# A change to a kernel

A Trainium2 kernel in Tile. Each change is traced through the code before it is run; then its result is given, and at the end why.

## The inputs

From the reference program:

~~~python
D_MODEL = 1024
BATCH = 1
SEQ = 1024
DEPTH = 1
D_MIX = 2 * D_MODEL
D_POOL = D_MIX // 2
D_MLSTM = D_MIX - D_POOL
POOL_WINDOWS = (2, 4, 8, 16)
N_POOL_GROUPS = len(POOL_WINDOWS)
POOL_GROUP_DIM = D_POOL // N_POOL_GROUPS
N_HEADS = 4
HEAD_DIM = D_MLSTM // N_HEADS
QKV_BLOCK = 4
N_QKV_BLOCKS = D_MLSTM // QKV_BLOCK
CONV_WIDTH = 5
CHUNK = 128
N_DIRS = 2
EPS = 1e-6
NEG_INF = -1e30
D_MIX_2 = D_MODEL
HEAD_DIM_2 = 64
W_A = D_MIX_2 // 4
W_B = D_MIX_2 // 4
W_C = D_MIX_2 - W_A - W_B
N_HEADS_A = W_A // HEAD_DIM_2
N_Q_HEADS = W_C // HEAD_DIM_2
GQA_GROUP = 4
N_KV_HEADS = N_Q_HEADS // GQA_GROUP
KV_W = N_KV_HEADS * HEAD_DIM_2
CONV_WIDTH_2 = 31
CONV_PAD = CONV_WIDTH_2 // 2
WINDOW = 128
BLOCK = 128
N_BUCKETS = 32
MAX_DISTANCE = 128
LN_EPS = 1e-5
NEG_INF_2 = -1e30
DEEPNORM_ALPHA = (2 * DEPTH) ** 0.25
DEEPNORM_BETA = (8 * DEPTH) ** -0.25
SPLITS = (W_A, W_A, W_A,
          W_B, W_B, W_B,
          W_C, KV_W, KV_W, W_C)
_drawn_inputs = setup_inputs
def setup_inputs(seed=0):
    out = dict(first_inputs(seed))
    for name, value in second_inputs(seed + 1).items():
        if name != "x":
            out[name + "_2"] = value
    return out
def setup_inputs(seed=0):
    import zlib
    import numpy as np
    out = dict(_drawn_inputs(seed))
    spreads = {}
    factors = {'conv_b': 3.953,
     'ln_in_b_2': 2.77,
     'gmlp_ln_g_2': 8.0,
     'gmlp_ln_b_2': 53.043,
     'b_spatial_2': 6.273,
     'conv_b_2': 8.0,
     'conv_ln_g_2': 8.0,
     'conv_ln_b_2': 39.963,
     'attn_sink_2': 64.0,
     'rel_bias_2': 5.475,
     'post_ln_b_2': 2.737}
    for name, (base, spread) in spreads.items():
        noise = np.random.default_rng([zlib.crc32(name.encode()), seed]).standard_normal(out[name].shape)
        drawn = base * np.exp(spread * noise) if base else spread * noise
        out[name] = __import__('jax').numpy.asarray(drawn.astype(out[name].dtype))
    for name, factor in factors.items():
        out[name] = (out[name] * factor).astype(out[name].dtype)
    return out
~~~

## The kernel

This version passes the check below. Parts that the changes do not touch are left out, as marked.

~~~python
import math
from contextlib import ExitStack
import numpy as np
import concourse.bass as bass
import concourse.tile as tile
from concourse import mybir
F32 = mybir.dt.float32
F32R = mybir.dt.float32r
BF16 = mybir.dt.bfloat16
AF = mybir.ActivationFunctionType
ALU = mybir.AluOpType
DRAM = bass.MemoryType.DRAM
PSUM = bass.MemoryType.PSUM
P = 128
S = 1024
NJ = S // P
D = 1024
KD = D // P
NH = 4
HD = 256
WINDOWS = (2, 4, 8, 16)
NB = 64 // 2
EPS = 1e-6
LN_EPS = 1e-5
BIG = 1e30
ALPHA = 2.0 ** 0.25
GELU_C = math.sqrt(2.0 / math.pi)
V_GIN, V_PSC, V_CB, V_MHW, V_SKIP, V_CW = 0, 8, 16, 24, 32, 40
V_CW2, V_CB2, V_CLG, V_CLB, V_EDGE = 80, 142, 144, 146, 148
NV = 208
class Net:
    def __init__(self, tc, a, out, dbg=None):
        self.tc, self.nc, self.a, self.out, self.dbg = tc, tc.nc, a, out, dbg or {}
        self.uid = 0
        self.pb = {"b": 4, "pj": 4}
    def name(self, s):
        self.uid += 1
        return f"{s}_{self.uid}"
    def pool(self, stack, name, side="left", bufs=1):
        return stack.enter_context(
            self.tc.tile_pool(name=name, bufs=bufs, side=side, reuse_waits="tile")
        )
    def t(self, pool, shape, tag, dt=F32, bufs=None):
        return pool.tile(shape, dt, tag=tag, name=self.name(tag), bufs=bufs)
    def bank(self, tag="b"):
        return self.ps.tile([P, 512], F32, tag=tag, name=self.name(tag), bufs=self.pb[tag])
    def load(self, dst, src):
        self.nc.sync.dma_start(dst, src)
    def split(self, src, hi, lo, lo_eng):
        self.nc.scalar.activation(hi, src, AF.Copy)
        lo_eng.tensor_tensor(lo, src, hi.bitcast(F32), ALU.subtract)
    def mm(self, *args, **kw):
        self.nc.tensor.matmul(*args, **kw)
    def tr(self, out, in_, n=P):
        self.nc.tensor.transpose(out, in_, self.ident[:n, :n])
    def slot(self, dt=F32):
        return self.t(self.ws, [P, KD, P], "w", dt)
    def weight(self, src, lo_eng=None):
        raw = self.slot()
        self.load(raw[:], src)
        hi = self.slot(F32R)
        lo = self.slot(F32R)
        self.split(raw[:], hi[:], lo[:], lo_eng or self.nc.gpsimd)
        return hi, lo
    def half_t(self, b, wts, xhi, xlo, h):
        whi, wlo = wts
        sl = slice(h * 512, (h + 1) * 512)
        n = 0
        for w, x in ((whi, xhi), (whi, xlo), (wlo, xhi)):
            for k in range(KD):
                self.mm(b[:], w[:, k, :], x[:, k, sl], start=n == 0, stop=n == 3 * KD - 1)
                n += 1
    def proj_t(self, src, xhi, xlo, lo_eng=None):
        wts = self.weight(src, lo_eng)
        banks = [self.bank("pj"), self.bank("pj")]
        for h in range(2):
            self.half_t(banks[h], wts, xhi, xlo, h)
        return banks
    def proj_t2(self, srcs, xhi, xlo):
        wts = [self.weight(x) for x in srcs]
        banks = [[self.bank("pj"), self.bank("pj")] for _ in srcs]
        for h in range(2):
            for b, w in zip(banks, wts):
                self.half_t(b[h], w, xhi, xlo, h)
        return banks
    def rsqrt(self, out, in_, n):
        self.nc.gpsimd.tensor_tensor(
            out, in_, self.mhalf[:, 0:1].to_broadcast([P, n]), ALU.pow
        )
    def setup(self, stack):
        nc, a = self.nc, self.a
        c = self.pool(stack, "const")
        self.ps = stack.enter_context(self.tc.tile_pool(name="ps", bufs=3, space=PSUM))
        self.dram = stack.enter_context(
            self.tc.tile_pool(name="dram", bufs=1, space=DRAM)
        )
        self.cst = self.t(c, [P, 3 * P], "cst")
        self.ident = self.cst[:, 0:P]
        self.mask = [self.cst[:, P : 2 * P], self.cst[:, 2 * P : 3 * P]]
        self.vec = self.t(c, [P, NV], "vec")
        self.mhalf = self.t(c, [P, 1], "mhalf")
        self.hvec = self.t(c, [P, V_EDGE], "hvec")
        d = self.dram
        self.d_h = d.tile([S, D], F32, name="d_h")
        self.d_x2 = d.tile([S, D], F32, name="d_x2")
        self.d_q = d.tile([KD, P, S], F32, name="d_q")
        self.d_qq = d.tile([4, P, S], F32, name="d_qq")
        self.d_v = d.tile([NJ, P, D], F32, name="d_v")
        self.d_c = d.tile([NJ, P, D], F32, name="d_c")
        self.d_wz = d.tile([KD, P, S], F32, name="d_wz")
        self.d_sk = d.tile([KD, P, S], F32, name="d_sk")
        self.d_m = d.tile([2, NJ, NH, P], F32, name="d_m")
        self.d_w = d.tile([2, NJ, NH, P], F32, name="d_w")
        self.d_dc = d.tile([2, NH, NJ], F32, name="d_dc")
        self.d_bias = d.tile([8, P, 512], F32, name="d_bias")
    def consts(self):
        nc, a = self.nc, self.a
        nc.vector.memset(self.mhalf[:], -0.5)
        self.load(self.cst[:], a["consts"])
        self.load(self.vec[:], a["vec"])
        nc.vector.tensor_scalar(self.hvec[:], self.vec[:, 0:V_EDGE], 0.5, None, ALU.mult)
# ... lines 122 to 169 left out
    def zgate(self, banks, out):
        nc = self.nc
        for h in range(2):
            sl = slice(h * 512, h * 512 + 512)
            nc.scalar.activation(out[:, sl], banks[h][:], AF.Tanh, scale=0.5)
            nc.vector.scalar_tensor_tensor(
                out[:, sl], out[:, sl], 1.0, banks[h][:], ALU.add, ALU.mult
            )
    def pool_branch(self, uhi, ulo, yhi, ylo):
        nc, a = self.nc, self.a
        PADL = 8
# ... lines 181 to 232 left out
            def zproj(g):
                zz = []
                for i in range(2):
                    banks = self.proj_t(a["w_in"][8 + 2 * g + i], uhi, ulo)
                    z = self.t(p, [P, S], "z", bufs=3)
                    self.zgate(banks, z)
                    zz.append(z)
                return zz
# ... lines 241 to 300 left out
    def mx_branch(self, uhi, ulo, cT, sts, gacc):
        nc, a = self.nc, self.a
        with ExitStack() as st:
# ... lines 304 to 307 left out
            def fold(i):
# ... lines 309 to 315 left out
                A = self.t(p, [P, P], "A", bufs=2)
# ... lines 317 to 344 left out
            def post(i, um, A, rc, rv):
                c = cT[:, i, :]
                for which, src, r, dst in ((0, um[:, 2 : S + 2], rv, self.d_v), (1, c, rc, self.d_c)):
                    stg = self.t(p, [P, NJ, P], "stg", bufs=4)
                    for j0 in range(0, NJ, 3):
# ... lines 350 to 355 left out
                        if which == 0:
                            nc.scalar.activation(stg[:, j0 : j0 + nj, :], b3[:, :, 0:P], AF.Copy)
                        else:
                            nc.vector.tensor_copy(stg[:, j0 : j0 + nj, :], b3[:, :, 0:P])
                        ga = gacc[:, j0 : j0 + nj, :]
                        if i == 0 and which == 0:
                            nc.vector.tensor_copy(ga, b3[:, :, P:144])
                        else:
                            nc.vector.tensor_tensor(ga, ga, b3[:, :, P:144], ALU.add)
                    self.load(dst[:, :, i * P : (i + 1) * P].rearrange("j p c -> p j c"), stg[:])
# ... lines 366 to 418 left out
    def gates(self, gacc, gsm):
        nc, a = self.nc, self.a
        R = 36
        DR = (slice(0, 4), slice(32, 36))
        with ExitStack() as st:
# ... lines 424 to 426 left out
            def rows(tag):
                return self.t(p, [R, NJ, P], tag)
# ... lines 429 to 455 left out
            def flat(x, d):
                v = x[DR[d]].rearrange("r j t -> r (j t)")
                return v if d == 0 else v[:, ::-1]
            for d in range(2):
                nc.vector.tensor_tensor_scan(flat(b, d), flat(mk, d), flat(rf, d), 0.0, ALU.mult, ALU.add)
# ... lines 461 to 470 left out
            for d in range(2):
                rev = slice(None, None, 1 if d == 0 else -1)
                nc.vector.tensor_tensor_scan(
                    mn[DR[d], rev], cm[DR[d], rev, ends[d]], b[DR[d], rev, ends[d]], 0.0, ALU.max, ALU.add
# ... lines 475 to 530 left out
    def ln_head_t(self, p, hs, sts, free, j):
        nc = self.nc
        tk = slice(j * P, (j + 1) * P)
        def fetch(src):
            if len(free) < 2:
                t = self.t(p, [P, KD, P], "rw", bufs=2)
                parts = [t[:, 0:4, :], t[:, 4:8, :]]
            else:
                parts = [sts[:, free.pop(0), :, :] for _ in range(2)]
            for q, x in enumerate(parts):
                self.load(x, src[4 * q : 4 * q + 4, :, tk].rearrange("k p t -> p k t"))
            return [x.rearrange("p k t -> p (k t)") for x in parts]
# ... lines 543 to 551 left out
    def mlstm(self, hs, sts, om):
        nc = self.nc
        with ExitStack() as st:
# ... lines 555 to 559 left out
            C = {}
# ... lines 561 to 563 left out
            def prep(step, d):
                j = step if d == 0 else NJ - 1 - step
                tk = slice(j * P, (j + 1) * P)
                rc = d * 4
# ... lines 568 to 607 left out
            def core(step, d, vt, pt, cn, qt):
                j = step if d == 0 else NJ - 1 - step
                rc = d * 4
                for h in range(NH):
# ... lines 612 to 623 left out
                    if step < NJ // 2:
                        nc.scalar.activation(hsl, b[:, 0:HD], AF.Copy, scale=den[:])
                    else:
                        nc.vector.scalar_tensor_tensor(hsl, b[:, 0:HD], den[:], hsl, ALU.mult, ALU.add)
                    if step == NJ - 1:
                        continue
                    x = (d * NH + h) * NJ + j
                    for k in range(2):
# ... lines 632 to 634 left out
                        if step == 0:
                            nc.scalar.activation(C[d, h][:, k, :], sb[:, 0 : HD + 2], AF.Copy)
                        else:
                            nc.vector.scalar_tensor_tensor(
                                C[d, h][:, k, :],
# ... lines 640 to 671 left out
    def ln_stats(self, p, x):
        nc = self.nc
        st6 = self.t(p, [P, 2, 6], "ls6", bufs=2)
        mv = self.t(p, [P, 2], "lmv", bufs=2)
        for q in range(2):
            nc.vector.bn_stats(st6[:, q, :], x[:, q * 512 : (q + 1) * 512])
        nc.vector.bn_aggr(mv[:], st6[:].rearrange("p a b -> p (a b)"))
        return mv
    def ln_apply(self, x, mu, rs, g, b):
        nc = self.nc
        nc.vector.scalar_tensor_tensor(x, x, mu, g, ALU.subtract, ALU.mult)
        nc.vector.scalar_tensor_tensor(x, x, rs, b, ALU.mult, ALU.add)
    def bcast_row(self, pool, r, tag):
        t = self.t(pool, [P, D], tag)
        self.load(t[:], self.a["rows"][r : r + 1, :].to_broadcast([P, D]))
        return t
    def background(self, gen):
        self.bg = gen
    def tick(self, n=None):
        while self.bg is not None and (n is None or n > 0):
            try:
                next(self.bg)
            except StopIteration:
                self.bg = None
            if n is not None:
                n -= 1
# ... lines 698 to 700 left out
        def conv():
            for i in range(2):
                cw = V_CW2 + 31 * i
                nc.vector.tensor_scalar(
                    acc[:, i, :], yps[i][:, 0:S], self.hvec[:, cw : cw + 1], self.vec[:, V_CB2 + i : V_CB2 + i + 1], ALU.mult, ALU.add
                )
                yield
                for k in range(1, 31):
                    nc.vector.scalar_tensor_tensor(
                        acc[:, i, :], yps[i][:, k : k + S], self.hvec[:, cw + k : cw + k + 1], acc[:, i, :], ALU.mult, ALU.add
                    )
                    yield
# ... lines 713 to 766 left out
    def gelu2(self, p, out, z):
        nc = self.nc
        n = z.shape[-1]
        t1 = self.t(p, [P, 512], "g1", bufs=3)[:, 0:n]
        nc.scalar.activation(t1, z, AF.Square)
        nc.vector.tensor_scalar(t1, t1, 0.044715, 1.0, ALU.mult, ALU.add)
        nc.vector.tensor_tensor(t1, t1, z, ALU.mult)
        nc.scalar.activation(t1, t1, AF.Tanh, scale=GELU_C)
        nc.vector.scalar_tensor_tensor(out, t1, 1.0, z, ALU.add, ALU.mult)
# ... lines 776 to 850 left out
    def kv_proj(self, xhi, xlo, kh, kl, vn):
        nc, a = self.nc, self.a
        banks = self.proj_t(a["w_in_2"][4], xhi, xlo)
        for flip in range(2):
            for h in range(2):
                sl = slice(h * 512, h * 512 + 512)
                for kv in range(2):
                    r = slice(kv * 64, kv * 64 + 64)
                    o = slice(64 - kv * 64, 128 - kv * 64) if flip else r
                    nc.scalar.activation(kh[o, kv, sl], banks[h][r, :], AF.Copy)
            for h in range(2):
                sl = slice(h * 512, h * 512 + 512)
                for kv in range(2):
                    r = slice(kv * 64, kv * 64 + 64)
                    o = slice(64 - kv * 64, 128 - kv * 64) if flip else r
                    nc.vector.tensor_tensor(kl[o, kv, sl], banks[h][r, :], kh[o if flip else r, kv, sl].bitcast(F32), ALU.subtract)
        self.tick(6)
        vT = self.slot()
# ... lines 869 to 874 left out
    def v_back(self, vT, vn):
        nc = self.nc
        for q in range(2):
            b = self.bank()
            for n in range(4):
                self.tr(b[:, n * P : (n + 1) * P], vT[:, 4 * q + n, :])
            b4 = b[:].rearrange("p (n g e) -> p n g e", n=4, g=2)
            hi, lo = vn[:, 4 * q : 4 * q + 4, :, 0:64], vn[:, 4 * q : 4 * q + 4, :, 64:128]
            nc.scalar.activation(hi, b4, AF.Copy)
            nc.vector.tensor_tensor(lo, b4, hi.bitcast(F32), ALU.subtract)
    def q_proj(self, i, xhi, xlo):
        nc, a = self.nc, self.a
        banks = self.proj_t(a["w_in_2"][i], xhi, xlo)
        qT = self.slot()
        for h in range(2):
            nc.scalar.activation(
                qT[:, 4 * h : 4 * h + 4, :],
                banks[h][:].rearrange("p (k t) -> p k t", t=P),
                AF.Copy,
                scale=0.125,
            )
        self.load(self.d_qq[i], qT[:].rearrange("p k t -> p (k t)"))
    def att_prep(self, p, n):
        nc = self.nc
        tq = slice(n * P, (n + 1) * P)
        ql = self.slot()[:, 0:4, :]
        self.load(ql, self.d_qq[:, :, tq].rearrange("i p t -> p i t"))
        qe = self.t(p, [P, 4, P], "qe", F32R, bufs=2)
        qo = self.t(p, [P, 4, P], "qo", F32R, bufs=2)
        lo, up = slice(0, 64), slice(64, 128)
        nc.scalar.activation(qe[lo], ql[lo], AF.Copy)
        nc.scalar.activation(qo[up], ql[up], AF.Copy)
        nc.vector.tensor_tensor(qe[up], ql[lo], qe[lo].bitcast(F32), ALU.subtract)
        nc.vector.tensor_tensor(qo[lo], ql[up], qo[up].bitcast(F32), ALU.subtract)
        small = [self.t(p, [P, 8], t, bufs=3) for t in ("mx", "sm", "nm", "es", "rd")]
        k0 = max(n - 1, 0) * P
        k1 = min(n + 2, NJ) * P
        return n, qe, qo, k0, k1 - k0, k0 - (n - 1) * P, small
    def att_scores(self, p, st, g, bias, sink, kh, kl):
        nc = self.nc
        n, qe, qo, k0, nk, bo, (mx, sm, nm, es, rd) = st
        gs = slice(4 * g, 4 * g + 4)
        sc = []
        for h in range(4 * g, 4 * g + 4):
            b = self.bank()
            q, hr = (qe, slice(0, 64)) if h % 2 == 0 else (qo, slice(64, 128))
            self.mm(b[:, 0:nk], q[:, h // 2, :], kh[:, g, k0 : k0 + nk], start=True, stop=False)
            self.mm(b[:, 0:nk], q[hr, h // 2, :], kl[hr, g, k0 : k0 + nk], start=False, stop=True)
            s = self.t(p, [P, 384], "s", bufs=8)
            nc.vector.tensor_tensor_reduce(
                out=s[:, 0:nk],
                in0=b[:, 0:nk],
                in1=bias[:, h, bo : bo + nk],
                scale=1.0,
                scalar=-BIG,
                op0=ALU.add,
                op1=ALU.max,
                accum_out=mx[:, h : h + 1],
            )
            sc.append(s)
        nc.vector.tensor_tensor(mx[:, gs], mx[:, gs], sink[:, gs], ALU.max)
        nc.vector.tensor_scalar(nm[:, gs], mx[:, gs], -1.0, None, ALU.mult)
        nc.vector.tensor_tensor(es[:, gs], sink[:, gs], mx[:, gs], ALU.subtract)
        nc.scalar.activation(es[:, gs], es[:, gs], AF.Exp)
        for i, s in enumerate(sc):
            h = 4 * g + i
            nc.scalar.activation(
                s[:, 0:nk], s[:, 0:nk], AF.Exp, bias=nm[:, h : h + 1], accum_out=sm[:, h : h + 1]
            )
        return sc
    def att_norm(self, st, g, sc):
        nc = self.nc
        n, qe, qo, k0, nk, bo, (mx, sm, nm, es, rd) = st
        gs = slice(4 * g, 4 * g + 4)
        nc.vector.tensor_tensor(rd[:, gs], sm[:, gs], es[:, gs], ALU.add)
        nc.vector.reciprocal(rd[:, gs], rd[:, gs])
        for i, s in enumerate(sc):
            h = 4 * g + i
            nc.gpsimd.tensor_scalar(s[:, 0:nk], s[:, 0:nk], rd[:, h : h + 1], 0.5, ALU.mult, ALU.mult)
    def att_tr(self, p, st, g, sc):
        nc = self.nc
        nk = st[4]
        nb = nk // P
        ph = self.t(p, [P, 3, 4, P], "ph", F32R)
        pl = self.t(p, [P, 3, 4, P], "pl", F32R)
        for i, s in enumerate(sc):
            b = self.bank()
            for q in range(nb):
                self.tr(b[:, q * P : (q + 1) * P], s[:, q * P : (q + 1) * P])
            b3 = b[:, 0:nk].rearrange("p (q t) -> p q t", t=P)
            o = (i % 2) * 2 + i // 2
            nc.scalar.activation(ph[:, 0:nb, o, :], b3, AF.Copy)
            nc.vector.tensor_tensor(pl[:, 0:nb, o, :], b3, ph[:, 0:nb, o, :].bitcast(F32), ALU.subtract)
        return ph, pl
    def att_pv(self, st, g, sc, ph, pl, vn, y2):
        nc = self.nc
        n, qe, qo, k0, nk, bo, small = st
        nb = nk // P
        ob = self.bank("pj")
        m = 0
        for x in (ph, pl):
            for q in range(nb):
                self.mm(ob[:], vn[:, k0 // P + q, g, :], x[:, q, :, :], start=m == 0, stop=m == 2 * nb - 1)
                m += 1
        t = sc[-1]
        lo, up = slice(0, 64), slice(64, 128)
        for o, i, c in ((lo, up, 0), (up, lo, 256)):
            nc.scalar.activation(t[o, 0:256], ob[i, c : c + 256], AF.Copy)
            nc.vector.tensor_tensor(t[o, 0:256], ob[o, c : c + 256], t[o, 0:256], ALU.add)
        y = y2[:, 4 + 2 * g : 6 + 2 * g, n * P : (n + 1) * P]
        nc.gpsimd.tensor_tensor(y, y, t[:, 0:256].rearrange("p (a t) -> p a t", t=P), ALU.mult)
    def att_start(self, p, kh, kl):
        a = self.a
        bias = self.t(p, [P, 8, 384], "bias")
        d = self.d_bias[:]
        self.load(
            bias[:], bass.AP(tensor=d.tensor, offset=d.offset + 127, ap=[[511, P], [P * 512, 8], [1, 384]])
        )
        sink = self.t(p, [P, 8], "sink")
        self.load(sink[:], a["sink"][None, :].to_broadcast([P, 8]))
        return bias, sink, kh, kl
    def att_out(self, p1, common, vn, y2, xhi, xlo, xst):
        nc, a = self.nc, self.a
        with ExitStack() as st:
            p = self.pool(st, "att")
            def scores(b, g):
                return self.att_scores(p, b, g, *common)
            gates = {}
            ws = {}
            def tiles(pool, c, kh):
                ws[c, kh] = [self.t(pool, [P, 4, 512], f"f{x}{c}{kh}", F32R) for x in ("hi", "lo")]
            def convert(c, kh, q, eng):
                raw = self.slot()[:].rearrange("p (m k) c -> p m k c", m=2)
                m = 4 * c + 2 * q
                self.load(raw, a["w_out_2"][m : m + 2, :, 4 * kh : 4 * kh + 4, :].rearrange("m p k c -> p m k c"))
                hi, lo = (x[:, :, q * 256 : q * 256 + 256].rearrange("p k (m c) -> p m k c", c=P) for x in ws[c, kh])
                self.split(raw, hi, lo, eng)
            def gate(i, h):
                if h == 0:
                    gates[i] = self.weight(a["w_in_2"][6 + i]), [self.bank("pj"), self.bank("pj")]
                w, banks = gates[i]
                self.half_t(banks[h], w, xhi, xlo, h)
                if h:
                    self.zgate(banks, y2[:, 4 + i, :])
            blk = [self.att_prep(p1, 0)]
            live = {}
            def unit(u):
                if u < 2 * NJ:
                    n, g = divmod(u, 2)
                    live[u] = blk[n], g, scores(blk[n], g)
                    if g == 0 and n + 1 < NJ:
                        blk.append(self.att_prep(p1, n + 1))
            def stage(u, first=None, second=None):
                if u - 1 in live:
                    pt = self.att_tr(p, *live[u - 1])
                if u in live:
                    self.att_norm(*live[u])
                if first:
                    first()
                if u - 1 in live:
                    self.att_pv(*live.pop(u - 1), *pt, vn, y2)
                unit(u + 1)
                if second:
                    second()
            unit(0)
            gate(0, 0)
            gate(0, 1)
            stage(0, lambda: gate(1, 0), lambda: gate(1, 1))
            stage(1, lambda: gate(2, 0), lambda: gate(2, 1))
            tiles(self.pool(st, "w2a"), 0, 0)
            for q in range(2):
                convert(0, 0, q, nc.gpsimd)
            stage(2, lambda: (gate(3, 0), gate(3, 1)))
            xst.close()
            r = self.pool(st, "w2", side="right")
            for c, kh in ((0, 1), (1, 0), (1, 1)):
                tiles(r, c, kh)
            for q in range(2):
                convert(0, 1, q, nc.vector)
            pg, pb = self.bcast_row(r, 3, "row3"), self.bcast_row(r, 4, "row4")
            def start(j):
                yh, yl = self.slot(F32R), self.slot(F32R)
                self.split(y2[:, :, j * P : (j + 1) * P], yh[:], yl[:], nc.gpsimd)
                x = self.t(r, [P, D], "x2l", bufs=2)
                self.load(x[:], self.d_x2[j * P : (j + 1) * P, :])
                return yh, yl, x
            def part(c, kh, yh, yl, x):
                if kh == 0:
                    gates[c] = self.bank("pj")
                b = gates[c]
                hi, lo = ws[c, kh]
                n = 12 * kh
                for yy, w in ((yh, hi), (yh, lo), (yl, hi)):
                    for k in range(4):
                        self.mm(b[:], yy[:, 4 * kh + k, :], w[:, k, :], start=n == 0, stop=n == 3 * KD - 1)
                        n += 1
                if kh:
                    sl = slice(c * 512, c * 512 + 512)
                    nc.vector.scalar_tensor_tensor(x[:, sl], x[:, sl], ALPHA, b[:], ALU.mult, ALU.add)
            def finish(j, x):
                mv = self.ln_stats(r, x)
                ve = self.t(r, [P, 1], "lve", bufs=2)
                rs = self.t(r, [P, 1], "lrs", bufs=2)
                nc.vector.tensor_scalar(ve[:], mv[:, 1:2], LN_EPS, None, ALU.add)
                self.rsqrt(rs[:], ve[:], 1)
                for c in range(2):
                    sl = slice(c * 512, c * 512 + 512)
                    self.ln_apply(x[:, sl], mv[:, 0:1], rs[:], pg[:, sl], pb[:, sl])
                    self.load(self.out[j * P : (j + 1) * P, sl], x[:, sl])
            lag = 5
            for u in range(3, 2 * NJ + lag):
                j, c = divmod(u - lag, 2)
                if j < 0:
                    stage(u)
                    for q in range(2):
                        convert(1, u - 3, q, nc.gpsimd)
                    continue
                if c == 0:
                    y = start(j)
                stage(u, lambda: part(c, 0, *y), lambda: part(c, 1, *y))
                if c:
                    finish(j, y[2])
    def build(self):
        with ExitStack() as top:
            self.setup(top)
            self.ws = self.pool(top, "ws", bufs=6)
            hp = self.pool(top, "hp", side="right")
            ust = ExitStack()
            up = self.pool(ust, "up")
            uhi = self.t(up, [P, KD, S], "uhi", F32R)
            ulo = self.t(up, [P, KD, S], "ulo", F32R)
            self.front(uhi, ulo)
            self.bias_rows()
            with ExitStack() as st:
                yp = self.pool(st, "yp", side="right")
                yhi = self.t(hp, [P, KD, S], "big", F32R)
                ylo = self.t(yp, [P, KD, S], "ylo", F32R)
                self.pool_branch(uhi, ulo, yhi, ylo)
                self.out_pool(yhi, ylo)
            sst = ExitStack()
            gsm = self.pool(sst, "gsm", side="right")
            sts = self.t(gsm, [P, NJ, NH, P], "sts")
            cT = self.t(hp, [P, KD, S], "big")
            gap = self.pool(ust, "gap")
            gacc = self.t(gap, [P, NJ, 16], "gacc")
            self.mx_branch(uhi, ulo, cT, sts, gacc)
            self.mz_branch(uhi, ulo, cT, gacc, gsm)
            ust.close()
            hs = self.t(hp, [P, NJ, D], "big")
            with ExitStack() as st:
                om = OutM(self, st, hs)
                self.mlstm(hs, sts, om)
                sst.close()
                xst = ExitStack()
                xp = self.pool(xst, "xp", side="right")
                x2hi = self.t(xp, [P, KD, S], "x2hi", F32R)
                x2lo = self.t(xp, [P, KD, S], "x2lo", F32R)
                om.rest(x2hi, x2lo)
            y2 = self.t(hp, [P, KD, S], "big")
            with ExitStack() as keep:
                kp = self.pool(keep, "attk")
                kh = self.t(kp, [P, 2, S], "kh", F32R)
                kl = self.t(kp, [P, 2, S], "kl", F32R)
                vn = self.t(kp, [P, NJ, 2, P], "vn", F32R)
                cst = ExitStack()
                cf = self.pool(cst, "confa", side="right")
                acc = self.t(cf, [P, 2, S], "acc")
                self.conf_front(cf, x2hi, x2lo, acc)
                self.spatial(x2hi, x2lo, y2)
                p1 = self.pool(keep, "att1")
                common = self.att_start(p1, kh, kl)
                vT = self.kv_proj(x2hi, x2lo, kh, kl, vn)
                back = self.conf_back(acc)
                for i in range(4):
                    self.q_proj(i, x2hi, x2lo)
                    if i == 0:
                        self.v_back(vT, vn)
                        self.tick()
                    else:
                        next(back, None)
                for i in range(2):
                    self.zgate(self.proj_t(self.a["w_in_2"][14 + i], x2hi, x2lo), y2[:, 2 + i, :])
                    self.nc.vector.scalar_tensor_tensor(
                        y2[:, 2 + i, :], acc[:, i, :], 0.5, y2[:, 2 + i, :], ALU.mult, ALU.mult
                    )
                cst.close()
                self.att_out(p1, common, vn, y2, x2hi, x2lo, xst)
class OutM:
    def __init__(self, net, st, hs):
        self.n, self.hs, self.st = net, hs, st
        self.hp = net.pool(st, "wmh")
        self.pw = net.pool(st, "wmw")
        self.w = {}
        self.ys = {}
        self.open = {}
    def tiles(self, pool, c, kh):
        n = self.n
        self.w[c, kh] = [n.t(pool, [P, 4, 512], f"m{x}{c}{kh}", F32R) for x in ("hi", "lo")]
    def fetch(self, raws, c, kh, q):
        n = self.n
        raw = n.t(raws, [P, KD, P], "rw", bufs=2)[:].rearrange("p (m k) c -> p m k c", m=2)
        n.load(raw, n.a["w_out"][1, 4 * c + 2 * q : 4 * c + 2 * q + 2, :, 4 * kh : 4 * kh + 4, :].rearrange("m p k c -> p m k c"))
        return raw
    def convert(self, raw, c, kh, q, eng):
        hi, lo = (
            x[:, :, q * 256 : q * 256 + 256].rearrange("p k (m c) -> p m k c", c=P) for x in self.w[c, kh]
        )
        self.n.split(raw, hi, lo, eng)
    def start(self, j):
        n = self.n
        yh, yl = n.slot(F32R), n.slot(F32R)
        n.split(self.hs[:, j, :].rearrange("p (k t) -> p k t", t=P), yh[:], yl[:], n.nc.gpsimd)
        self.ys[j] = [yh, yl, None]
    def fetch_h(self, j):
        n = self.n
        h = n.t(self.hp, [P, D], "h", bufs=2)
        n.load(h[:], n.d_h[j * P : (j + 1) * P, :])
        self.ys[j][2] = h
    def part(self, j, c, kh):
        n = self.n
        yh, yl, _ = self.ys[j]
        if kh == 0:
            self.open[j, c] = n.bank("pj")
        b = self.open[j, c]
        hi, lo = self.w[c, kh]
        i = 12 * kh
        for yy, w in ((yh, hi), (yh, lo), (yl, hi)):
            for k in range(4):
                n.mm(b[:], yy[:, 4 * kh + k, :], w[:, k, :], start=i == 0, stop=i == 23)
                i += 1
    def add(self, j, c):
        h = self.ys[j][2]
        sl = slice(c * 512, c * 512 + 512)
        self.n.nc.vector.tensor_tensor(h[:, sl], h[:, sl], self.open.pop((j, c))[:], ALU.add)
    def half(self, j, c):
        self.part(j, c, 0)
        self.part(j, c, 1)
        self.add(j, c)
    def finish(self, j):
        n, nc = self.n, self.n.nc
        h = self.ys[j][2]
        p = self.hp
        go, g2, b2 = self.rows
        ss = n.t(p, [P, 2], "ss", bufs=2)
        for c in range(2):
            sl = slice(c * 512, c * 512 + 512)
            nc.scalar.activation(n.bank()[:], h[:, sl], AF.Square, accum_out=ss[:, c : c + 1])
        nc.vector.tensor_tensor(h[:], h[:], go[:], ALU.mult)
        mv = n.ln_stats(p, h)
        v = n.t(p, [P, 3], "v", bufs=2)
        nc.vector.tensor_tensor(v[:, 0:1], ss[:, 0:1], ss[:, 1:2], ALU.add)
        nc.vector.tensor_scalar(v[:, 0:1], v[:, 0:1], 1.0 / D, EPS, ALU.mult, ALU.add)
        nc.vector.reciprocal(v[:, 1:2], v[:, 0:1])
        nc.vector.tensor_scalar(v[:, 1:2], mv[:, 1:2], v[:, 1:2], LN_EPS, ALU.mult, ALU.add)
        n.rsqrt(v[:, 0:2], v[:, 0:2], 2)
        nc.vector.tensor_tensor(v[:, 2:3], v[:, 0:1], v[:, 1:2], ALU.mult)
        n.ln_apply(h[:], mv[:, 0:1], v[:, 2:3], g2[:], b2[:])
        n.load(n.d_x2[j * P : (j + 1) * P, :], h[:])
    def xpose(self, j):
        n, nc = self.n, self.n.nc
        h = self.ys[j][2]
        tk = slice(j * P, (j + 1) * P)
        for q in range(2):
            b = n.bank()
            for k in range(4):
                n.tr(b[:, k * P : (k + 1) * P], h[:, (4 * q + k) * P : (4 * q + k + 1) * P])
            b3 = b[:].rearrange("p (k t) -> p k t", t=P)
            hi = self.xhi[:, 4 * q : 4 * q + 4, tk]
            nc.scalar.activation(hi, b3, AF.Copy)
            nc.vector.tensor_tensor(self.xlo[:, 4 * q : 4 * q + 4, tk], b3, hi.bitcast(F32), ALU.subtract)
    def early(self, raws):
        n = self.n
        for c, kh in ((0, 0), (0, 1), (1, 0)):
            self.tiles(self.pw, c, kh)
            for q in range(2):
                self.convert(self.fetch(raws, c, kh, q), c, kh, q, n.nc.gpsimd if q else n.nc.vector)
                yield
        for j in (4, 3):
            self.start(j)
            self.fetch_h(j)
            self.half(j, 0)
            yield
        self.start(5)
        self.last = [self.fetch(raws, 1, 1, q) for q in range(2)]
    def bridge(self):
        n = self.n
        p = n.pool(self.st, "wmc")
        self.tiles(p, 1, 1)
        for q in range(2):
            self.convert(self.last[q], 1, 1, q, n.nc.vector)
        self.part(4, 1, 0)
        self.part(3, 1, 0)
        yield
        self.part(5, 0, 0)
        self.part(5, 0, 1)
        self.part(5, 1, 0)
        yield
        self.rows = [n.bcast_row(p, r, f"row{r}") for r in range(3)]
    def rest(self, xhi, xlo):
        self.xhi, self.xlo = xhi, xlo
        order = (4, 3, 5, 2, 1, 0, 6, 7)
        for i, j in enumerate(order):
            if i >= 2:
                self.fetch_h(j)
            if i >= 3:
                self.half(j, 0)
                self.half(j, 1)
            else:
                self.part(j, 1, 1)
                if i == 2:
                    self.add(j, 0)
                self.add(j, 1)
            if i + 3 < NJ:
                self.start(order[i + 3])
            self.finish(j)
            if i:
                self.xpose(order[i - 1])
        self.xpose(order[-1])
def _layout(i):
    f = np.float32
    def arr(n):
        return np.asarray(i[n])
    def mt(w):
        k, m = w.shape
        return w.reshape(k // P, P, m // P, P).transpose(2, 1, 0, 3)
# ... lines 1300 to 1309 left out
    def blk(w, tr):
        if tr:
            w = w.transpose(0, 2, 1)
        r = np.zeros((KD, P, P), f)
        w = w.reshape(KD, 32, 4, 4)
        for n in range(32):
            r[:, 4 * n : 4 * n + 4, 4 * n : 4 * n + 4] = w[:, n]
        return r
# ... lines 1318 to 1321 left out
    def ch(a):
        return np.asarray(a).reshape(-1, P).T
# ... lines 1324 to 1332 left out
    out["vec"] = np.concatenate(
        [
            ch(arr("norm_in_g")[0]), ch(arr("pool_scale")[0]), ch(arr("conv_b")[0]), ch(arr("mh_norm_w")[0]),
            ch(arr("skip_w")[0]), cw, cw2, ch(arr("conv_b_2")[0]), ch(arr("conv_ln_g_2")[0]),
            ch(arr("conv_ln_b_2")[0]), np.tile(edge.reshape(1, 60), (P, 1)),
# ... lines 1338 to 1359 left out
def kernel(**inputs):
    import concourse.bacc as bacc
    from concourse.bass_utils import run_bass_kernel_spmd
    data = _layout(inputs)
    nc = bacc.Bacc("TRN2", target_bir_lowering=False, num_devices=1)
    arrays, aps = {}, {}
    for n, a in data.items():
        arrays[f"in_{n}_dram"] = a
        aps[n] = nc.dram_tensor(f"in_{n}_dram", a.shape, mybir.dt.from_np(a.dtype), kind="ExternalInput").ap()
    out = nc.dram_tensor("out_0_dram", (S, D), F32, kind="ExternalOutput").ap()
# ... lines 1370 to 1374 left out
~~~

## The check

Each version is built for the chip and then run in the instruction-level simulator with its race detector on. The run must end, and the outputs must be finite and agree with the reference within bounds. A version can fail by a data race, a semaphore race, a deadlock, NaN or inf, wrong values, a read of memory that it has not written, or a refusal by the build. The simulator fills memory that was never written with NaN and refuses most reads of bytes that still belong to an earlier tile. Tile gives a tile its slot at its first write; tiles of one tag take their slots in the order in which the code first writes them, while other ready work may be reordered; a deadlock over slots is found when the kernel is built.

## Change 1, to the kernel above

~~~diff
--- before.py
+++ after.py
@@ -1081,19 +1081,20 @@
                     sl = slice(c * 512, c * 512 + 512)
                     self.ln_apply(x[:, sl], mv[:, 0:1], rs[:], pg[:, sl], pb[:, sl])
                     self.load(self.out[j * P : (j + 1) * P, sl], x[:, sl])
-            lag = 5
+            lag = 3
             for u in range(3, 2 * NJ + lag):
                 j, c = divmod(u - lag, 2)
                 if j < 0:
                     stage(u)
+                else:
+                    if c == 0:
+                        y = start(j)
+                    stage(u, lambda: part(c, 0, *y), lambda: part(c, 1, *y))
+                    if c:
+                        finish(j, y[2])
+                if u < 5:
                     for q in range(2):
                         convert(1, u - 3, q, nc.gpsimd)
-                    continue
-                if c == 0:
-                    y = start(j)
-                stage(u, lambda: part(c, 0, *y), lambda: part(c, 1, *y))
-                if c:
-                    finish(j, y[2])
     def build(self):
         with ExitStack() as top:
             self.setup(top)
~~~

### Trace

1. The diff, in order.
 - `lag = 5` becomes `lag = 3`. The loop `range(3, 2 * NJ + lag)` now runs u = 3..18 instead of 3..20, and `divmod(u - lag, 2)` gives other (j, c) pairs. Touched: tags "w", "x2l", "pj", and the reads of `y2`.
 - The `continue` goes. `start`, `stage` and `finish` move into an `else`, and `stage(u)` alone stays for j < 0.
 - `convert(1, u - 3, q, nc.gpsimd)` moves below them, under `if u < 5`. Touched: tiles `ws[1, 0]` and `ws[1, 1]` (tags fhi10, flo10, fhi11, flo11) and two "w" slots per trip.

2. Loop by hand, before. u=3 gives divmod(-2,2) = (-1,0): `stage(3)`, then `convert(1, 0, ...)`. u=4 gives (-1,1): `stage(4)`, then `convert(1, 1, ...)`. u=5 gives (0,0), the first `start(0)`. All four weight tile pairs were therefore written before any `part` call.

3. Loop by hand, after. u=3 gives (0,0), u=4 gives (0,1), u=5 gives (1,0). A middle trip, u=10, gives (3,1). The last trips, u=17 and u=18, give (7,0) and (7,1). The `j < 0` branch is never taken. Sixteen trips cover eight blocks with two column halves each, so every output row block is still stored.

4. Is `y2` complete when `start(j)` splits it? `start(j)` runs at u = 2j+3. Units 2j and 2j+1 belong to block n = j, and `stage(u)` does `att_pv` of u-1, so unit 2j+1 is finished in stage 2j+2, traced one trip earlier. For j=0 that is `stage(2)`; for j=7 unit 15 is consumed in stage 16 and `start(7)` comes at u=17. Channels 4..7 need `gate(0)` to `gate(3)`, and `gate(3, 1)` sits in `stage(2)`. Inside that stage the gate calls precede `att_pv`. The reads of `y2` follow their writers in code order, and the dependency on the tile orders them.

5. Trip u=3. `y = start(0)` takes yh, yl and an "x2l" tile. `stage(3, part(0,0), part(0,1))` runs. `part(0, 0)` reads `ws[0, 0]`, converted for both q before `stage(2)`. `part(0, 1)` reads `ws[0, 1]`, converted by `for q in range(2): convert(0, 1, q, nc.vector)` before the loop. Both are full. After the stage, `u < 5` holds and `convert(1, 0, q, nc.gpsimd)` writes both 256-column halves of `ws[1, 0]`.

6. Trip u=4, (j, c) = (0, 1). The call is `stage(u, lambda: part(c, 0, *y), lambda: part(c, 1, *y))`. The `first` lambda is `part(1, 0)`, which reads `hi, lo = ws[1, 0]`. Its writer was traced at the end of trip 3, so it is covered. The `second` lambda is `part(1, 1)`, which reads `hi, lo = ws[1, 1]`. Who has written that pair by then?

7. Writers of `ws[1, 1]`. `tiles(r, c, kh)` for (1, 1) only calls `pool.tile` and writes nothing. The only writer is `convert(1, 1, q, eng)`, through `self.split(raw, hi, lo, eng)`. `convert` appears with (0,0) and (0,1) before the loop, and in the loop with kh = u - 3. The value kh = 1 occurs only at u = 4, in the `if u < 5` block that now stands below `stage(4, ...)`. The sequence is `part(1, 1)`, then `finish(0, y[2])`, then `convert(1, 1, 0)` and `convert(1, 1, 1)`. No earlier line writes these bytes under that name.

8. Which instructions read? In `part(1, 1)`, n starts at 12, and `self.mm(b[:], yy[:, 4 + k, :], w[:, k, :], ...)` runs for (yh, hi), (yh, lo), (yl, hi) and k = 0..3, twelve matmuls. All of them take `w` from the fhi11 or flo11 tile. Since dependencies follow the order in which the code is traced, the matmul has no producer to wait for. The later split becomes a write after read and is held behind the matmuls, so no schedule can place the conversion first. This is not a timing matter.

9. What is in those bytes? Pool "w2" is opened on the right side just after `xst.close()`, the side where "xp" with x2hi and x2lo stood. Whether fhi11 falls within those old bytes or on bytes nothing wrote is not worked out here. In either case the tile's own data is not there: the read hits never-written memory or bytes of an earlier tile. Since a tile gets its slot at its first write, the read even precedes the slot. The operand shape is legal, [128, 512] F32R in SBUF, so no hardware rule is broken by the instruction itself.

10. Does the same hold in later trips? At u=6, (1, 1), `part(1, 1)` comes after the conversions of trip 4, so only block 0's second column half is hit.

11. Slots of tag "w", six of them. At u=3: yh, yl, then ql of `att_prep(3)` (unit(4) has g == 0 and n + 1 = 3), then two raws. At u=4: unit(5) has g = 1, so no ql, then two raws. That is seven first writes, with yh and yl held until `part(1, 1)` at u=4. The ql frees after its casts and each raw after its split into `ws[1, 0]`. The seventh finds a free slot, with no cycle: no instruction releasing a slot waits on that seventh write, precisely because the matmuls have no edge to the conversion.

12. PSUM tag "pj", four banks. At u=3 `part(0, 0)` opens one, `att_pv` takes one and `part(0, 1)` closes with the vector add. u=4 repeats this. `start=n == 0` is true only at kh = 0, so the group opens once and stops at n = 23. One accumulation bank and one `ob` are live; four suffice.

13. Tag "x2l", two slots: x of block j is stored by `finish(j)` before `start(j + 1)` in code order, and x of j + 2 waits for those stores. Nothing closes a cycle.

14. Weighing. The fault in steps 6 to 9 is certain on every schedule and is met in trip u=4, before any output of block 0 could be compared. Slots, banks and `y2` ordering hold. The expected failure is a read of a tile whose bytes have not been written. A refusal at build because the tile has no slot yet is the nearest alternative, and NaN in the output comes after that, if the read itself were let through.

Verdict before the run: it reads memory that it has not written, or goes out of bounds (chance of passing: 2 in 100).

### Result

The version read memory that it had not written, or went out of bounds.

~~~text
RuntimeError: Attempt to read data for sbuf tensor fhi11_1384_8729 (id: 837) accessed memory that's potentially conflicting with
  - x2hi_993_6003 (line 44, 
~~~

## Trying a fix

Steps 6 to 9 found this fault: fhi11 in the message is the hi tile of `ws[1, 1]`, and x2hi_993_6003 the earlier owner of those bytes. The text is cut after "line 44,". Moving each trip's conversion above `stage(u)` supplies the missing writer.

~~~diff
--- before.py
+++ after.py
@@ -1085,4 +1085,7 @@
             for u in range(3, 2 * NJ + lag):
                 j, c = divmod(u - lag, 2)
+                if u < 5:
+                    for q in range(2):
+                        convert(1, u - 3, q, nc.gpsimd)
                 if j < 0:
                     stage(u)
@@ -1093,7 +1096,4 @@
                     if c:
                         finish(j, y[2])
-                if u < 5:
-                    for q in range(2):
-                        convert(1, u - 3, q, nc.gpsimd)
     def build(self):
         with ExitStack() as top:
~~~

`ws[1, 0]` is now written at the head of trip 3 and `ws[1, 1]` at the head of trip 4, ahead of `part(1, 0)` and `part(1, 1)`. The new risk is tag "w": two raws join yh and yl in trip 4, four of six slots, with ql released by traced casts. Pool sizes stay the same. A slot cycle or a second hidden fault at `lag = 3` looks unlikely. Chance of passing: 90 in 100.

The patched version passed the check.

The run confirms that `lag = 3` works once `ws[1, 1]` is converted ahead of its reader; it was not run on a chip. The patch cures the fault. It gives up the change's placement of the conversions below the stage. Only trip 4 needed the move, since `ws[1, 0]` is first read there; a version that moves trip 4's conversion alone was not run. The branch `if j < 0:` stays, never taken.

## Why change 1 failed

The rule that decides the case is in the stated check: most reads of bytes that still belong to an earlier tile are refused, and this matmul operand's was. Before the change, `lag = 5` kept the first `part` call in trip 5, behind both conversion trips.

By the code a chip would be harmed too: in block 0's columns 512 to 1023, the `kh = 1` half of the sum would be formed with leftover bytes instead of `w_out_2`. `finish(0, y[2])` takes its statistics over the whole row, so the other columns would follow. That is not run.

The trace in hindsight. The decision fell in steps 6 and 7. Step 8's twelve matmuls and step 10's limit to block 0 also recount correctly; step 10's "second column half" holds for the sums, not for the rows that `finish(0, y[2])` stores. Step 9 left open whether fhi11 lay over old xp bytes or over bytes nothing wrote; the message settles it as x2hi. Step 14's doubt about a build refusal is settled as well, since the build let the read through. A deadlock over slots is found at the build, and the failing version got through it, so the slots and banks counted in steps 11 to 13 close without a deadlock in the order counted there. The patched version passes with `lag = 3` and the raws taken ahead of the stage. Step 11's closing does not rest on the missing edge: ql and the raws of trip 3 give back their slots without those matmuls.

To carry over. When the lag of a software-pipelined loop is shortened or a conversion moves below the consuming call, list for each early trip which (c, kh) weight tile is read and which has already been converted. A tile whose only writer comes after the read in program order, in the same trip or a later one, is read before its data exists.
